# A change to a kernel

A Trainium2 kernel in raw Bass. Each change is traced through the code before it is run; then its result is given, and at the end why.

## The inputs

From the reference program:

~~~python
D_MODEL = 2048
BATCH = 1
SEQ = 256
DEPTH = 2
HEAD_DIM = 64
EPS = 1e-6
NEG = -1e30
A_WIDTH = D_MODEL // 2
A_BLOCKS = 16
A_BLOCK = A_WIDTH // A_BLOCKS
CONV_WIDTH = 4
RG_C = 8.0
B_HEADS = (D_MODEL // 2) // HEAD_DIM
B_WIDTH = B_HEADS * HEAD_DIM
DILATION_PAIRS = ((128, 1), (512, 4), (2048, 16))
EVEN_IN = 2 * A_WIDTH + 3 * B_WIDTH
EVEN_MIX = A_WIDTH + B_WIDTH
C_HEADS = D_MODEL // (2 * HEAD_DIM)
C_QK = HEAD_DIM
C_V = 2 * HEAD_DIM
ODD_IN = C_HEADS * (4 * C_QK + C_V)
ODD_MIX = C_HEADS * C_V
Q_BLOCK = 128
ROPE_THETA = 500000.0
ROT_DIM = HEAD_DIM // 4
D_FF = -(-8 * D_MODEL // (3 * 256)) * 256
N_EVEN = (DEPTH + 1) // 2
N_ODD = DEPTH // 2
kernel_name = "hybrid_rglru_dilated_diffattn_encoder"
~~~

The reference program's inputs, by name, type and shape:

~~~text
x: float32 [1, 256, 2048]
norm_mix_pre: float32 [2, 2048]
norm_mix_post: float32 [2, 2048]
norm_ffn_pre: float32 [2, 2048]
norm_ffn_post: float32 [2, 2048]
ev_w_in: float32 [1, 2048, 5120]
ev_conv_w: float32 [1, 4, 1024]
ev_conv_b: float32 [1, 1024]
ev_w_r: float32 [1, 2, 16, 64, 64]
ev_b_r: float32 [1, 2, 1024]
ev_w_i: float32 [1, 2, 16, 64, 64]
ev_b_i: float32 [1, 2, 1024]
ev_lam: float32 [1, 2, 1024]
ev_w_out: float32 [1, 2048, 2048]
od_w_in: float32 [1, 2048, 6144]
od_lam_q1: float32 [1, 64]
od_lam_k1: float32 [1, 64]
od_lam_q2: float32 [1, 64]
od_lam_k2: float32 [1, 64]
od_subln: float32 [1, 128]
od_w_out: float32 [1, 2048, 2048]
ffn_w_gate: float32 [2, 2048, 5632]
ffn_w_up: float32 [2, 2048, 5632]
ffn_w_down: float32 [2, 5632, 2048]
~~~

## The kernel

This version passes the check below. Parts that the changes do not touch are left out, as marked.

~~~python
import math
from contextlib import ExitStack
import numpy as np
import concourse.bass as bass
from concourse import mybir
F32 = mybir.dt.float32
F32R = mybir.dt.float32r
BF16 = mybir.dt.bfloat16
ALU = mybir.AluOpType
ACT = mybir.ActivationFunctionType
AX = mybir.AxisListType
P = 128
T = 256
NT = T // P
D = 2048
KC = 512
KT = KC // P
NC = D // KC
EPS = 1e-6
NEG = -1e30
HD = 64
# ... lines 22 to 27 left out
NF = DFF // KC
# ... lines 29 to 31 left out
RAW, HI, LO = 3, 4, 3
BLOCK_RAW = 5
# ... lines 34 to 36 left out
WARM_UP = 5
TILE_UNITS = 3
RG_X = 6
KEYS_SLOT = ((20, 31), (4,))
XP = T + CONV - 1
PAR = 3 * 2 * AT + (CONV + 1) * AT
C_LAM, C_BR, C_BI, C_CW, C_CB = 0, 2 * AT, 4 * AT, 6 * AT, 6 * AT + CONV * AT
HEADS_OF_GROUP = 8
SERIES = 9
class Task:
    def __init__(self, kind, b=0, layer=None, slot=None, passes=(0, 3), src=None, what=None, g=0, t=0, c=0, i=0,
                 n=0, u=0, s=0, head=0, head_free=0, v_group=0, evac=None):
        self.kind, self.b, self.layer = kind, b, layer
        self.slot, self.passes = slot, passes
        self.src, self.what = src, what
        self.g, self.t, self.c, self.i = g, t, c, i
        self.n, self.u, self.s = n, u, s
        self.head, self.head_free, self.v_group, self.evac = head, head_free, v_group, evac
        self.rope = 0
        self.hi = self.e = self.m = self.stat = self.sq = self.update = self.gained = None
        self.prev_pt = self.tok_free = self.stage_free = None
class Slot:
    def __init__(self, u, kg, n, first, last, w, cb=0, region="h", layer=0):
        self.u, self.n, self.first, self.last, self.layer = u, n, first, last, layer
        self.w, self.kg, self.cb, self.lhs = w, kg, cb, (region, kg)
        self.recurrent = w == "ev_out" and kg < 2
        self.adds, self.starts = w in ("ev_out", "od_out", "down"), w != "down" and kg == 0
        self.pre, self.early, self.mid, self.post = [], [], [], []
# ... lines 65 to 70 stand in the diff
class Body:
    def __init__(self, layer, j, index, u, n, e, m, n_head):
        self.layer, self.j, self.index, self.first = layer, j, index, j == 0
        self.base, self.e, self.m = u, e, m
        self.u = {name: u + i for i, name in enumerate(ENTRIES)}
        if self.first:
            self.u["P1"] = u - 1
        self.up, self.gate, self.down = n, n + 1, n + 2
# ... lines 79 to 84 stand in the diff
class Tail:
    def __init__(self, e, m):
        self.e, self.m = e, m
def ahead(u, lead):
    return u + 1 + min(lead, 1 + max(u, 0) // 2)
class Plan:
    def __init__(self):
        self.u = self.n = self.e = self.m = self.heads = self.ropes = 0
        self.stats = self.squares = self.updates = self.xm = 0
        self.y_gains, self.y_counts = {"pool": 0, "dve": 0}, {}
        self.source = {}
        self.ready, self.read, self.pt, self.parts = {}, {}, {}, []
        self.stat, self.update, self.squared, self.y_gained = {}, {}, {}, {}
        self.bodies = 0
        self.place, self.formed, self.heads_of = {}, {}, []
    def slot(self, w, kg, n, first, last, **where):
        self.u += 1
        return Slot(self.u - 1, kg, n, first, last, w, **where)
def mixer_slots(plan, layer):
    slots, evacs, b = [], {}, 2 * layer
    def unit(w, kg, cb, region, first, last):
        slots.append(plan.slot(w, kg, plan.n, first, last, cb=cb, region=region, layer=layer))
        plan.n += last
    if layer == 0:
        order = ([("xr", g, 2 + g) for g in range(2)] + [("gate", g, g) for g in range(2)]
                 + [(w, g, 4 + 2 * i + g) for g in range(2) for i, w in enumerate("qkv")])
        groups, w_in, w_out = 2, "ev_in", "ev_out"
    else:
        order = [(w, g, 4 * i + g) for g in range(4) for i, w in enumerate("qkv")]
        groups, w_in, w_out = 4, "od_in", "od_out"
    def put(slot, front=False, **what):
        task = Task(layer=layer, b=b, **what)
        slots[slot].post.insert(0, task) if front else slots[slot].post.append(task)
        return task
    if layer == 0:
        for kg in range(NC):
            for _, g, cb in order[:2]:
                slots.append(plan.slot(w_in, kg, plan.n + g, kg == 0, kg == NC - 1, cb=cb, region="h", layer=layer))
        plan.n += 2
    for i, (what, g, cb) in enumerate(order):
# ... lines 125 to 131 left out
        evacs[what, g] = put(s, kind="evac", what=what, g=g, n=slots[s].n, u=slots[s].u, s=s, head_free=head_free)
        if what in ("q", "k"):
            evacs[what, g].rope = plan.ropes
# ... lines 135 to 139 left out
    for (what, g), evac in evacs.items():
        if what != "v":
            for t in range(NT):
                if (what, g) == ("xr", 0):
                    slots[evac.s + 1].mid.append(Task("T", b, layer, src=what, g=g, t=t, evac=evac))
                else:
                    put(evac.s + 1 + (what in ("q", "k")), kind="T", src=what, g=g, t=t, evac=evac)
    starts = [evacs["v", g].s + 1 + 2 * (layer == 0 and g == 0) for g in range(groups)]
    for s in range(len(slots)):
        for kind, lag in (("s0", 0), ("pt", 1), ("pv", 2), ("s", 0)):
            for g, start in enumerate(starts):
                i = s - start - lag
                if 0 <= i < HEADS_OF_GROUP:
                    task = put(s, kind=kind, g=g, i=i, n=plan.heads + HEADS_OF_GROUP * g + i, v_group=evacs["v", g].n)
                    if kind == "pt" and layer == 1:
                        slots[s].early.append(Task("difference", n=task.n))
    for g, start in enumerate(starts):
        kg = g + 2 if layer == 0 else g
        last_head = plan.heads + HEADS_OF_GROUP * (g + 1) - 1
        if layer == 1:
            put(start + HEADS_OF_GROUP + 1, kind="heads", g=g)
            slots[start + HEADS_OF_GROUP + 2].early.append(Task("heads_scale", g=g))
        for t in range(NT):
# ... lines 163 to 165 left out
            task = Task("T", b, layer, src="tok", g=kg, t=t, head=last_head)
            slots[s].post.insert(t if kg == 2 else len(slots[s].post), task)
    plan.heads += HEADS_OF_GROUP * groups
    if layer == 0:
        slot_of = [(12, 17, 21, 25)[i // 2] + 2 * (i % 2) for i in range(AT)]
        for i, s in enumerate(slot_of):
            put(RG_FIRST + i, kind="rg_conv", i=i)
            put(s, kind="rg_gates", i=i)
            slots[s + 1].mid.append(Task("rg_decay", b, layer, i=i))
# ... lines 175 to 178 left out
            if i + 2 < AT:
                put(s + RAW + 1, kind="gate_weights", i=i + 2)
# ... lines 181 to 187 left out
        put(s, kind="zero_keys", i=i)
    put(len(slots) - 12, kind="gains")
    slots[-12].post[-1].b = b + 1
    return slots
def half(slot, t, after_high=(), after_low=()):
    if not after_high and not after_low:
        return [Task("half", slot=slot, t=t)]
    high, low, rest = (Task("half", slot=slot, t=t, passes=(j, j + 1)) for j in range(3))
    return [high, *after_high, low, *after_low, rest]
def hi(u):
    return Task("hi", u=u)
def lo(u):
    return Task("lo", u=u)
def add_output(slot, t):
    return [Task("add_output", slot=slot, t=t)] if slot.adds else []
def run(slots):
    tasks = []
    for s in slots:
        tasks += s.pre + half(s, 0) + s.early
        tasks += [hi(u) for u in range(max(TILE_UNITS, ahead(s.u - 1, HI_LEAD)), ahead(s.u, HI_LEAD))]
        tasks += [lo(u) for u in range(max(TILE_UNITS, ahead(s.u - 1, LO_LEAD)), ahead(s.u, LO_LEAD))]
        tasks += add_output(s, 0) + s.mid + half(s, 1) + add_output(s, 1) + s.post
    return tasks
def head_end(slots, body):
    def left(name):
        return Task("sums", 2 * body.layer + 1, body.layer, what=name)
    def ahead_of(slot, before, lead):
# ... lines 215 to 220 stand in the diff
        tasks += [hi(u) for u in ahead_of(s, before, HI_LEAD)] + [lo(u) for u in ahead_of(s, before, LO_LEAD)]
        before = s.u
        if i == len(slots) - 2:
            tasks += [left("S1"), left("S3"), left("S2"), left("S4")]
        if i == len(slots) - 1:
            tasks += [Task("form", src=body, what="P5"), hi(body.u["P5"]), lo(body.u["P5"])]
        tasks += half(s, 1) + s.post
    return tasks
def boundary_tasks(b):
    return (lambda c, t: Task("update", b, c=c, t=t), lambda c, t: Task("T", b, src="x", g=c, t=t),
            lambda c, t: Task("square", b, c=c, t=t))
def first_boundary(slots):
    square = boundary_tasks(0)[2]
    for c, s in ((2, 3), (3, 4)):
        slots[s].early += [Task("input_T", c=c), Task("input_lo", c=c)]
    slots[3].early.append(Task("load_parameters"))
    slots[4].early += [square(c, t) for c in range(2) for t in range(NT)]
    slots[5].early += [Task("input", c=c) for c in range(NC)]
    slots[5].early.append(Task("rms_x", 0))
    tile_units = [Task("tile_unit", slot=slot, u=slot.u) for slot in slots[:TILE_UNITS]]
    tasks = [task for task in run(slots) if not (task.kind == "half" and task.slot.u < TILE_UNITS)]
    def place(kind, u):
        return next(i for i, task in enumerate(tasks) if task.kind == kind and task.u == u)
    last_squares = place("hi", 7)
    tasks[last_squares:last_squares] = [square(c, t) for c in range(2, NC) for t in range(NT)]
    tasks.insert(place("evac", 6), tasks.pop(place("hi", 9)))
    tile_units.insert(2, Task("input_T", c=1))
    return tile_units + tasks
def y_tasks(b):
    return (lambda slot, t: Task("add_output", slot=slot, t=t), lambda slot, t: Task("y_square", b, slot=slot, t=t),
            lambda t: Task("rms_y", b, t=t), lambda c, t, engine="pool": Task("y_gain", b, c=c, t=t, what=engine))
def boundary(b, before, after):
# ... lines 253 to 257 left out
    tasks = [hi(u + 3)] + half(s0, 0) + [lo(u + 2)] + half(s1, 0) + half(s0, 1, [add(s1, 0), add(s0, 0)])
    tasks += [hi(u + 4), y_square(s1, 0)] + half(s2, 0, [lo(u + 3)]) + [add(s2, 0), y_square(s0, 0), add(s0, 1)]
    tasks += half(s1, 1) + half(s3, 0)
    tasks += [add(s1, 1), lo(u + 4), y_square(s2, 0), y_gain(1, 0), y_square(s0, 1), add(s3, 0), y_square(s1, 1), y_gain(0, 0), y_gain(1, 1, "dve"), y_gain(0, 1, "dve")]
    tasks += half(s2, 1, [y_square(s3, 0)]) + [rms_y(0), add(s2, 1), update(0, 0), hi(u + 5), y_square(s2, 1)]
    tasks += half(s3, 1)
    tasks += [update(1, 0), lo(u + 5), add(s3, 1), turn(0, 0), y_square(s3, 1), y_gain(2, 1), y_gain(2, 0), rms_y(1), turn(1, 0)]
    tasks += half(e, 0)
    tasks += half(f, 0, [update(0, 1), update(2, 0), hi(u + 6)], [y_gain(3, 0, "dve"), update(1, 1), turn(0, 1), square(0, 0)])
    tasks += [turn(1, 1)] + half(e, 1, [square(1, 1)])
    tasks += [update(2, 1), lo(u + 6), update(3, 0), hi(u + 7), y_gain(3, 1, "dve"), turn(2, 0), turn(2, 1), update(3, 1)]
    tasks += half(f, 1, [square(2, 0), lo(u + 7), square(2, 1)], [hi(u + 8)]) + half(g, 0, [square(1, 0)])
    tasks += [turn(3, 0), square(3, 0)] + half(g, 1)
    tasks += [turn(3, 1), square(0, 1), hi(u + 9), square(3, 1), hi(u + 10)] + half(h, 0) + [lo(u + 8)]
    tasks += half(h, 1, [Task("rms_x", b), *h.post]) + [lo(u + 9)]
    return tasks
def last_boundary(b, before):
# ... lines 275 to 278 left out
    tasks = half(s0, 0) + [hi(u + 3), lo(u + 2)] + half(s1, 0) + [add(s0, 0), y_square(s0, 0), y_gain(0, 0)]
    tasks += half(s2, 0) + [add(s1, 0), y_square(s1, 0), y_gain(1, 0)] + half(s0, 1)
    tasks += [add(s2, 0), y_square(s2, 0), y_gain(2, 0), lo(u + 3), add(s0, 1), y_square(s0, 1), y_gain(0, 1)]
    tasks += half(s1, 1) + [add(s1, 1), y_square(s1, 1), y_gain(1, 1)] + half(s3, 0) + half(s2, 1)
    tasks += [add(s3, 0), y_square(s3, 0), rms_y(0), y_gain(3, 0, "dve"), add(s2, 1), y_square(s2, 1)]
    tasks += [update(0, 0), update(1, 0), Task("store", c=0, n=2, t=0), update(2, 0), update(3, 0), Task("store", c=2, n=2, t=0)]
    tasks += half(s3, 1) + [add(s3, 1), y_square(s3, 1), y_gain(2, 1, "dve"), rms_y(1), y_gain(3, 1, "dve")]
    tasks += [update(0, 1), update(1, 1), Task("store", c=0, n=2, t=1), update(2, 1), Task("store", c=2, n=1, t=1)]
    tasks += [update(3, 1), Task("store", c=3, n=1, t=1)]
    return tasks
def number(plan, tasks):
    for task in tasks:
        if task.kind == "T":
# ... lines 292 to 295 left out
            key = {"x": ("x", task.b), "tok": ("y", task.layer)}.get(task.src, (task.src, task.layer))
            plan.ready[(*key, task.g, task.t)] = task.e
            plan.source[(*key, task.g, task.t)] = task
# ... lines 299 to 301 left out
            if task.src == "x":
                task.m = plan.xm
                task.update = plan.update.get((task.b, task.g, task.t))
# ... lines 305 to 309 left out
        elif task.kind in ("rms_x", "rms_y"):
# ... lines 311 to 313 left out
        elif task.kind in ("square", "y_square"):
            task.sq, task.update = plan.squares, plan.update.get((task.b, task.c, task.t))
            task.stat = plan.stat.get(("rms_x", task.b - 1, 0))
# ... lines 317 to 319 left out
        elif task.kind == "y_gain":
            task.sq, task.gained = plan.squared[task.b, task.c, task.t], plan.y_gains[task.what]
            plan.y_gained[task.b, task.c, task.t] = task.what, plan.y_gains[task.what]
            plan.y_gains[task.what] += 1
            plan.y_counts[task.b] = dict(plan.y_gains)
        if task.kind in ("evac", "silu"):
# ... lines 326 to 332 left out
        if task.kind in ("evac", "update", "pv", "s", "silu", "gate_up"):
            task.tok_free = [plan.read.get(("tok", t)) for t in range(NT)]
            task.stage_free = [plan.read.get(("stage", t)) for t in range(NT)]
        if task.kind == "s":
            task.prev_pt = plan.pt.get(task.n - 1)
        if task.kind == "half" and not task.slot.recurrent:
            region, kg = task.slot.lhs
            key = ("x", task.slot.b) if region == "h" else ("y", task.slot.layer)
            if region == "h" and task.slot.b == 0:
                task.m, task.hi = KT * (kg + 1), "xT"
            elif task.slot.w == "down":
                task.e, task.m = task.slot.block_e + task.t, task.slot.block_m + task.t
            else:
                turn = plan.source[(*key, kg, task.t)]
                task.e, task.m, task.hi = turn.e, turn.m, turn.src
def make_plan():
    plan, before = Plan(), None
    for layer in range(2):
        slots = mixer_slots(plan, layer)
        plan.heads_of.append(plan.heads)
        n_gate, n_up = plan.n, plan.n + 1
        head = [plan.slot(w, kg, n, kg == 0, kg == NC - 1, layer=layer)
                for w, n in (("gate", n_gate), ("up", n_up)) for kg in range(NC)]
        head[-1].u += 1
        for b, part in ((2 * layer, slots), (2 * layer + 1, head)):
            for slot in part:
                slot.b = b
        head[NC - 1].post.append(Task("silu", 2 * layer + 1, n=n_gate, u=head[NC - 1].u))
        head[-1].post += [Task("gate_up", n=n_gate, u=head[-1].u), Task("gains", 2 * layer + 2)]
        bodies = [Body(layer, j, plan.bodies + j, plan.u + len(ENTRIES) * j, plan.n + 2 + 6 * j, 0, 0, n_gate)
                  for j in range(NF - 1)]
        for body, after in zip(bodies, bodies[1:]):
# ... lines 365 to 367 left out
        plan.n += 6 * NF
        n_start = NC if before else 2 * NC
        start = boundary(2 * layer, before, slots[:NC]) if before else first_boundary(slots[:n_start])
        tasks = (start + run(slots[n_start:-NC]) + boundary(2 * layer + 1, slots[-NC:], head[:NC]) + head_end(head[NC:], bodies[0]))
        number(plan, tasks)
        plan.parts.append(Part(layer, tasks=tasks))
        for j in range(NF - 1):
            body = bodies[j]
            body.e, body.m = plan.e, plan.m
            plan.e += NT
            plan.m += NT
        plan.parts.append(Part(layer, bodies=bodies, tail=Tail(plan.e, plan.m)))
        assert plan.e % 2 == 0 and plan.n % 2 == 0
        plan.e += NT
        plan.m += NT
        for t in range(NT):
            plan.read["tok", t] = plan.e - NT + t
        before = [plan.slot("down", 0, plan.n - NC + cb, True, True, cb=cb, region="y", layer=layer) for cb in range(NC)]
        for slot in before:
            slot.block_e, slot.block_m = plan.e - NT, plan.m - NT
    tasks = last_boundary(4, before)
    number(plan, tasks)
    plan.parts.append(Part(tasks=tasks))
    place_loads(plan)
    return plan
class Place:
    def __init__(self, buf, count, free):
        self.buf, self.count, self.free = buf, count, free
# ... lines 396 to 421 stand in the diff
                weight = {"P4": "g0", "P5": "g0", "P6": "g0", "P7": "u0"}.get(name) or PLAIN.get(name, name)
                plan.place[body.u[name]] = plan.place[body.index, weight]
def trunk(nc, x, norm_mix_pre, norm_mix_post, norm_ffn_pre, norm_ffn_post,
          ev_w_in, ev_conv_w, ev_conv_b, ev_w_r, ev_b_r, ev_w_i, ev_b_i, ev_lam, ev_w_out,
          od_w_in, od_lam_q1, od_lam_k1, od_lam_q2, od_lam_k2, od_subln, od_w_out,
          ffn_w_gate, ffn_w_up, ffn_w_down, log_count, rope, identity, pre_T, x_T, out):
    plan = make_plan()
    weights = {"ev_in": [ev_w_in[0]], "ev_out": [ev_w_out[0]], "od_in": [None, od_w_in[0]],
               "od_out": [None, od_w_out[0]], "gate": ffn_w_gate, "up": ffn_w_up, "down": ffn_w_down}
    x_rows = x[0].rearrange("(t p) d -> p t d", p=P)
    out_rows = out[0].rearrange("(t p) d -> p t d", p=P)
    with ExitStack() as ctx:
        def sb(name, shape, dt=F32):
            return ctx.enter_context(nc.sbuf_tensor(name, shape, dt))
        def sem(name):
            return ctx.enter_context(nc.semaphore(name))
        raw = [sb(f"raw{i}", [P, KT, KC]) for i in range(RAW)]
        w_hi = [sb(f"w_hi{i}", [P, KT, KC], F32R) for i in range(HI)]
        w_lo = [sb(f"w_lo{i}", [P, KT, KC], F32R) for i in range(LO)]
        xs = sb("xs", [P, NT, D])
        yacc = sb("yacc", [P, NT, D])
        h_hi = sb("h_hi", [P, D // P, T], F32R)
        h_lo = sb("h_lo", [P, D // P, T], F32R)
        y_hi = sb("y_hi", [P, 2 * KT, T], F32R)
        y_lo = sb("y_lo", [P, 2 * KT, T], F32R)
        tok = sb("tok", [P, NT, KC])
        stage = sb("stage", [P, NT, KC])
        gx = sb("gx", [P, max(AT * XP, D)])
# ... lines 450 to 459 left out
        junk = sb("junk", [P, KC], BF16)
        par = sb("par", [P, PAR])
        rot = sb("rot", [P, 2, KC // HD, ROT])
# ... lines 463 to 468 left out
        with ExitStack() as attention:
            vb = [attention.enter_context(nc.sbuf_tensor(f"vb{i}", [P, NT, KC], F32)) for i in range(2)]
# ... lines 471 to 478 left out
        spare = [prob[:, :, :].rearrange("p a b -> p (a b)"), probT[:, :, :].rearrange("p a b -> p (a b)"), rgx[:, 0:KC], rgx[:, KC:2 * KC]]
# ... lines 480 to 491 left out
        halves = [part.rearrange("p (d t) -> p d t", d=2) for part in halves]
# ... lines 493 to 503 left out
        acc = [[ctx.enter_context(nc.psum_tensor(f"acc{i}{t}", [P, KC], F32)) for t in range(NT)] for i in range(2)]
# ... lines 505 to 507 left out
        landed = [sem(f"landed{i}") for i in range(BLOCK_RAW)]
# ... lines 509 to 541 left out
        s_done = sem("s_done")
# ... lines 543 to 593 left out
        def last_of(column, t):
            names = {"g": (("P2",), ("P4",)), "u": (("P3",), ())}[column][t]
            return max(names + (column + "2", column + "3"), key=ENTRIES.index)
        def first_of(column, t):
            names = {"g": (("P2",), ("P4",)), "u": (("P3",), ())}[column][t]
            return min(names + (column + "2", column + "3"), key=ENTRIES.index)
# ... lines 600 to 619 left out
        def _(sp):
            def load_tiles(u, src):
                for k in range(KT):
                    sp.dma_start(raw[u][:, k, :], src[k * P:(k + 1) * P, :]).then_inc(first_landed[u][k] if k < KT - 1 else landed[u], 16)
            def load(key, src):
                place = plan.place[key]
                for what, value in place.free:
                    sp.wait_ge(lo_done if what == "lo" else form_done, value)
                sp.dma_start(raw[place.buf][:, :, :], src.rearrange("(k p) n -> p k n", p=P)).then_inc(landed[place.buf], 16)
            def input_chunk(c):
                cols = slice(c * KC, (c + 1) * KC)
                sp.dma_start(xs[:, :, cols], x_rows[:, :, cols]).then_inc(x_in[c], 16)
            def input_T(c):
                tiles = slice(c * KT, (c + 1) * KT)
                sp.dma_start(xT[:, tiles, :], x_T.rearrange("(k p) t -> p k t", p=P)[:, tiles, :]).then_inc(xT_in[c], 16)
            def load_parameters():
                for row, src in ((C_LAM, ev_lam[0].rearrange("d (i p) -> (d i) p", p=P)),
                                 (C_BR, ev_b_r[0].rearrange("d (i p) -> (d i) p", p=P)),
                                 (C_BI, ev_b_i[0].rearrange("d (i p) -> (d i) p", p=P)),
                                 (C_CW, ev_conv_w[0].rearrange("j (i p) -> (j i) p", p=P)),
                                 (C_CB, ev_conv_b[0].rearrange("(i p) -> i p", p=P))):
                    sp.dma_start(packed[row:row + src.shape[0], :], src).then_inc(par_in, 16)
                for i, src in enumerate((od_lam_q1, od_lam_k1, od_lam_q2, od_lam_k2)):
                    sp.dma_start(lqk[:, HD * i:HD * (i + 1)], src[0].partition_broadcast(P)).then_inc(par_in, 16)
                sp.dma_start(sub_gain[:, :], od_subln[0].partition_broadcast(P)).then_inc(par_in, 16)
                sp.dma_start(logc[:, :, :], log_count.rearrange("(t p) k -> p t k", p=P)).then_inc(par_in, 16)
                sp.dma_start(ropes[:, :, :], rope.rearrange("(t p) k -> p t k", p=P)).then_inc(par_in, 16)
            def recurrence_weights(i):
                for j, w in enumerate((ev_w_r, ev_w_i)):
                    for half in range(2):
                        p0 = HD * half
                        sp.dma_start(rg_w[i % 2][p0:p0 + HD, 2 * j:2 * j + 2, p0:p0 + HD],
                                      w[0, :, 2 * i + half].rearrange("d e f -> e d f")).then_inc(rgw_in[i % 2], 16)
            def gains(b):
                if b == 1:
                    sp.wait_ge(rg_out, RG_OUT * AT)
                else:
                    sp.wait_ge(yg_pool, plan.y_counts[b - 1]["pool"])
# ... lines 658 to 663 stand in the diff
                src = weights[slot.w][slot.layer][rows, slot.cb * KC:(slot.cb + 1) * KC]
                if slot.u < TILE_UNITS:
                    load_tiles(slot.u, src)
                else:
                    load(slot.u, src)
# ... lines 669 to 674 stand in the diff
                    input_chunk(task.c)
                    if task.c == 0:
                        sp.dma_start(ident[:, :], identity).then_inc(ident_in, 16)
                elif task.kind == "input_T":
                    input_T(task.c)
                elif task.kind == "load_parameters":
                    load_parameters()
                elif task.kind == "gate_weights":
                    if task.i < 2:
                        sp.wait_ge(zero_done, 3)
                        sp.wait_ge(unit_done, 1)
                    else:
                        sp.wait_ge(gates_done, task.i - 1)
                    recurrence_weights(task.i)
                elif task.kind == "store":
                    cols = slice(task.c * KC, (task.c + task.n) * KC)
                    sp.wait_ge(upd_done, plan.update[4, task.c + task.n - 1, task.t] + 1)
                    sp.dma_start(out_rows[:, task.t, cols], xs[:, task.t, cols]).then_inc(stored, 16)
            for part in plan.parts:
                if part.tasks:
# ... lines 695 to 712 stand in the diff
        def _(act):
            def tile_hi(kt):
                act.activation(h_hi[:, kt, :], xT[:, kt, :], ACT.Copy, scale=pre[:, 0, kt:kt + 1]).then_inc(xT_hi, 1)
            def tile_unit(u):
                for k in range(KT):
                    act.wait_ge(first_landed[u][k] if k < KT - 1 else landed[u], 16)
                    act.activation(w_hi[u][:, k, :], raw[u][:, k, :], ACT.Copy).then_inc(hi_done if k == KT - 1 else first_hi, 1)
                    if u == 0 and k:
                        act.wait_ge(x0_in[k], 16)
                        tile_hi(k)
                    elif u == 2:
                        act.wait_ge(xT_in[1], 16)
                        tile_hi(KT + k)
            def chunk_hi(c):
                act.wait_ge(xT_in[c], 16)
                for kt in range(c * KT, (c + 1) * KT):
                    tile_hi(kt)
            def hi(u, formed=0):
                place = plan.place[u]
                if formed:
                    act.wait_ge(form_done, formed)
                else:
                    act.wait_ge(landed[place.buf], 16 * place.count)
                if u >= HI:
                    act.wait_ge(unit_done, u - HI + 1)
                act.activation(w_hi[u % HI][:, :, :], raw[place.buf][:, :, :], ACT.Copy).then_inc(hi_done, 1)
            def square(task):
# ... lines 740 to 751 left out
                act.activation(junk[:, :], src[:, task.t, c * KC:(c + 1) * KC], ACT.Square,
# ... lines 753 to 756 left out
            def evac(task):
                slot, n = task.n % 2, task.n
                for t in range(NT):
# ... lines 760 to 762 left out
                    if task.what == "v":
# ... lines 764 to 770 left out
                    func = ACT.Gelu_apprx_tanh if task.what == "gate" else ACT.Copy
# ... lines 772 to 779 left out
            def transposed(task):
# ... lines 781 to 788 left out
                if task.src == "gate":
# ... lines 790 to 802 left out
            def keys_transposed(task):
                t0, src = task.t * P, tp[task.e % 2]
                act.wait_ge(keys_zero, 3 if task.layer else task.g + 1)
                for m in range(2):
                    rows = slice(HD * m, HD * (m + 1))
                    ins = act.activation(keys[task.g % 2][rows, :, m, t0:t0 + P], src[rows, :, :], ACT.Copy)
# ... lines 809 to 825 left out
            def prob_transposed(task):
# ... lines 827 to 832 left out
                cols = 2 * T if task.layer == 0 else T
                act.activation(flat_pt[:, 0:cols], flat_tp[:, 0:cols], ACT.Copy).then_inc(tp_free[task.e % 2], 1)
# ... lines 835 to 853 left out
            def gates(i):
# ... lines 855 to 859 left out
                r, gate_i, a, tanh = [buf[i % 2] for buf in (rg_r, rg_i, rg_a, rg_t)]
# ... lines 861 to 876 left out
            def task_of(task):
# ... lines 878 to 881 left out
                elif task.kind == "hi":
                    hi(task.u, plan.formed.get(task.u, 0))
                elif task.kind == "sums":
                    left_high(task.what, task.layer)
                elif task.kind == "tile_unit":
                    tile_unit(task.u)
# ... lines 888 to 917 left out
            def left_high(name, layer):
                act.wait_ge(left_sum, LEFT.index(name) + 1 + len(LEFT) * layer)
                act.activation(left_hi[name], spare_of[name].rearrange("p (k c) -> p k c", k=KT), ACT.Copy).then_inc(left_hi_done, 1)
            def stage_wait(body, t):
                if body.first:
                    wait_acc(act, body.head_up, t)
                else:
                    act.wait_ge(tok_ready[t], body.index)
            def block(body):
                def high(name):
                    hi(body.u[name], body.form.get(name, 0))
                def high_next(name):
                    u = body.base + len(ENTRIES) + ENTRIES.index(name)
                    hi(u, body.next.form.get(name, 0) if body.next else 0)
                def copy_first():
                    act.wait_ge(unit_done, body.u["P1"] + 1)
                    if body.first:
                        act.wait_ge(left_lo_done, len(LEFT) * (body.layer + 1))
                    act.activation(spare[0], product1, ACT.Copy).then_inc(copied[0], 1)
                def copy_fifth():
                    act.wait_ge(unit_done, body.u["P5"] + 1)
                    if body.first:
                        act.wait_ge(left_lo_done, len(LEFT) * (body.layer + 1))
                    else:
                        act.wait_ge(tok_ready[1], body.index)
                    act.activation(spare[3], product5, ACT.Copy).then_inc(copied[1], 1)
                def silu_low():
                    wait_acc(act, body.gate, 0)
                    stage_wait(body, 0)
                    act.activation(stage[:, 0, :], spare[0], ACT.Silu, scale=rstd_x[:, 0:1]).then_inc(silu_done[0], 1)
                def silu_high():
                    wait_acc(act, body.gate, 1)
                    stage_wait(body, 1)
                    act.activation(stage[:, 1, :], spare[2], ACT.Silu, scale=rstd_x[:, 1:2]).then_inc(silu_done[1], 1)
                high("P3")
# ... lines 953 to 956 left out
                high("P2")
                high("P7")
                high("P4")
# ... lines 960 to 977 left out
            for part in plan.parts:
                if part.tasks:
                    for task in part.tasks:
                        task_of(task)
                    continue
                for body in part.bodies:
                    block(body)
                block_hi(part.tail)
        @block.tensor
        def _(pe):
# ... lines 988 to 991 left out
            def tile_unit(slot):
                u, n = slot.u, slot.n
                for k in range(KT):
                    for j, (a, w) in enumerate(((1, w_hi[u]), (1, w_lo[u]), (0, w_hi[u]))):
# ... lines 996 to 1004 left out
                        for t in range(NT):
                            mm = pe.matmul(acc[n][t][:, :], operand(slot.lhs, a, k, t), w[:, k, :],
                                           start=slot.first and k == 0 and j == 0, stop=False)
                            if k == KT - 1 and j == 2:
                                mm.then_inc(unit_done if t else half_done, 1)
            def product(u, n, lhs, first, last, t, passes=(0, 3), high=None, low=None):
                hi_tile, lo_tile = w_hi[u % HI], w_lo[u % LO]
                for j in range(*passes):
                    a, w = ((1, hi_tile), (1, lo_tile), (0, hi_tile))[j]
                    if j == 0:
                        pe.wait_ge(hi_done, u + 1)
                        if first and n >= 2:
# ... lines 1017 to 1023 left out
                    for k in range(KT):
                        mm = pe.matmul(acc[n % 2][t][:, :], operand(lhs, a, k, t), w[:, k, :],
                                       start=first and k == 0 and j == 0, stop=last and k == KT - 1 and j == 2)
                if passes[1] == 3:
# ... lines 1028 to 1039 left out
            def rows(kg, t):
                return [b[:, kg * KT:(kg + 1) * KT, t * P:(t + 1) * P] for b in (h_hi, h_lo)]
            def first_product(body):
                single(body.u["P1"], product1, *rows(0, 0), True, True)
# ... lines 1044 to 1051 left out
            def task_of(task):
                if task.kind == "half":
                    slot = task.slot
                    if slot.recurrent:
                        pe.wait_ge(rg_out, RG_OUT * KT * (slot.kg + 1))
                        product(slot.u, slot.n, slot.lhs, slot.first, slot.last, task.t, task.passes)
                        return
                    if task.hi == "xT":
                        product(slot.u, slot.n, slot.lhs, slot.first, slot.last, task.t, task.passes, high=(xT_hi, task.m - 1),
# ... lines 1061 to 1063 left out
                    product(slot.u, slot.n, slot.lhs, slot.first, slot.last, task.t, task.passes, high=high,
                            low=(tp_free[task.e % 2], task.e // 2 + 1))
                elif task.kind == "T":
                    if task.e == 0:
                        pe.wait_ge(ident_in, 16)
                    if task.src == "x":
                        pe.wait_ge(upd_done, task.update + 1)
                        src = xs[:, :, task.g * KC:(task.g + 1) * KC]
# ... lines 1072 to 1089 left out
                elif task.kind == "tile_unit":
                    tile_unit(task.slot)
# ... lines 1092 to 1107 left out
                elif task.kind == "s0":
# ... lines 1109 to 1128 left out
                    mm.then_inc(s_done, 1)
# ... lines 1130 to 1159 left out
            for part in plan.parts:
                if part.tasks:
                    for task in part.tasks:
# ... lines 1163 to 1167 left out
                def open_bank(body, name, column, t):
                    if name == first_of(column, t):
                        n = body.gate if column == "g" else body.up
# ... lines 1171 to 1175 left out
                def dense(body, name):
                    u, kg, column = body.u[name], int(name[1]), name[0]
                    n = body.gate if column == "g" else body.up
                    for t in range(NT):
                        product(u, n, ("h", kg), open_bank(body, name, column, t), name == last_of(column, t), t)
                def formed(body, name, bank, rows_of, start, stop):
                    left = {"P5": "S1", "P6": "S2", "P7": "S3", "P3": "S4"}.get(name)
                    if left:
                        if body.first:
                            pe.wait_ge(left_lo_done, len(LEFT) * body.layer + LEFT.index(left) + 1)
                        rows_of = (left_hi[left], left_lo[left])
                    single(body.u[name], bank, *rows_of, start, stop)
                def down(body, j):
                    for t in range(NT):
                        product(body.u[f"d{j}"], body.down + j, ("y", 0), True, True, t,
                                high=None if j else (t_hi, body.m + t + 1), low=None if j else (tp_free[t], body.e // 2 + 1))
                def block(body):
                    def turn():
                        for t in range(NT):
                            if body.first:
                                down_operand(body.e, t, (acc_free[body.head_up % 2][t], body.head_up // 2 + 1))
                            else:
                                down_operand(body.e, t, (tok_ready[t], body.index))
                    if not body.first:
                        turn()
                    for name in ENTRIES:
                        if name == "P1":
                            if not body.first:
                                pe.wait_ge(copied[0], body.index)
                                first_product(body)
                        elif name == "P5":
                            if not body.first:
                                pe.wait_ge(copied[1], body.index)
                            formed(body, name, product5, None, True, True)
                            if body.first:
                                turn()
                        elif name == "P6":
                            pe.wait_ge(acc_free[1][1], body.gate // 2)
                            formed(body, name, acc[1][1][:, :], None, True, True)
                        elif name == "P7":
                            pe.wait_ge(acc_free[0][1], body.up // 2)
                            formed(body, name, acc[0][1][:, :], None, True, True)
                        elif name == "P2":
                            formed(body, name, acc[1][0][:, :], rows(1, 0), open_bank(body, name, "g", 0), name == last_of("g", 0))
                        elif name == "P4":
                            formed(body, name, acc[1][1][:, :], rows(1, 1), open_bank(body, name, "g", 1), name == last_of("g", 1))
                        elif name == "P3":
                            formed(body, name, acc[0][0][:, :], None, open_bank(body, name, "u", 0), name == last_of("u", 0))
                        elif name[0] == "d":
                            down(body, int(name[1]))
                        else:
                            dense(body, name)
                for body in part.bodies:
                    block(body)
                for t in range(NT):
                    down_operand(part.tail.e, t, (tok_ready[t], part.bodies[-1].index + 1))
        @block.vector
        def _(dve):
# ... lines 1234 to 1237 left out
            def tile_unit(u):
# ... lines 1239 to 1251 left out
            def lo(u):
# ... lines 1253 to 1255 left out
                dve.tensor_tensor(w_lo[u % LO][:, :, :], raw[plan.place[u].buf][:, :, :],
                                  w_hi[u % HI][:, :, :].bitcast(F32), ALU.subtract).then_inc(lo_done, 1)
            def form(body, name):
                def weight(which):
                    place = plan.place[body.index, which]
                    dve.wait_ge(landed[place.buf], 16 * place.count)
                    return raw[place.buf][:, :, :]
                g0 = raw[plan.place[body.index, "g0"].buf][:, :, :]
                if name == "P5":
                    up = weight("u0")
                    dve.tensor_tensor(g0, up, g0, ALU.subtract).then_inc(form_done, 1)
                elif name == "P6":
                    dve.tensor_tensor(g0, weight("u1"), g0, ALU.subtract).then_inc(form_done, 1)
                elif name == "P7":
                    up = weight("u0")
                    dve.tensor_tensor(up, weight("u1"), up, ALU.subtract).then_inc(form_done, 1)
                else:
                    dve.tensor_tensor(g0, weight("g1"), g0, ALU.subtract).then_inc(form_done, 1)
# ... lines 1274 to 1276 left out
            def left_low(name, layer):
                dve.wait_ge(left_hi_done, LEFT.index(name) + 1 + len(LEFT) * layer)
# ... lines 1279 to 1299 left out
            def update(task):
# ... lines 1301 to 1304 left out
                cols = slice(task.c * KC, (task.c + 1) * KC)
                r = xs[:, task.t, cols]
                dve.scalar_tensor_tensor(r, yacc[:, task.t, cols], rstd_y[:, task.t:task.t + 1], r,
                                         ALU.mult, ALU.add).then_inc(upd_done, 1)
            def y_gain(task):
                dve.wait_ge(sq_done, task.sq)
                dve.wait_ge(gain_in, 16 * task.b)
                cols = slice(task.c * KC, (task.c + 1) * KC)
                y = yacc[:, task.t, cols]
                dve.tensor_tensor(y, y, post_gain[:, cols], ALU.mult).then_inc(yg_dve, 1)
            def add_output(n, u, cb, start, t):
                wait_product(dve, u, t)
                y, a = yacc[:, t, cb * KC:(cb + 1) * KC], acc[n % 2][t][:, :]
# ... lines 1318 to 1321 left out
            def softmax(task):
                n = task.n
                dve.wait_ge(s_done, n + 1)
# ... lines 1325 to 1378 left out
            def decay(i):
                r, a, t = [buf[i % 2] for buf in (rg_r, rg_a, rg_t)]
# ... lines 1381 to 1384 left out
            def scan(i):
                k = RG_SCAN * i
                gate_i, a, t = [buf[i % 2] for buf in (rg_i, rg_a, rg_t)]
# ... lines 1388 to 1405 left out
            def task_of(task):
# ... lines 1407 to 1413 left out
                elif task.kind == "y_gain" and task.what == "dve":
# ... lines 1415 to 1417 left out
                elif task.kind == "lo":
                    lo(task.u)
                elif task.kind == "form":
                    form(task.src, task.what)
                elif task.kind == "sums":
                    left_low(task.what, task.layer)
                elif task.kind == "tile_unit":
                    tile_unit(task.u)
# ... lines 1426 to 1498 left out
            def block(body):
                def low(name):
                    lo(body.u[name])
                def low_next(name):
                    lo(body.base + len(ENTRIES) + ENTRIES.index(name))
                def form_next(name):
                    if body.next:
                        form(body.next, name)
                def second():
                    dve.wait_ge(unit_done, body.u["P6"] + 1)
                    dve.wait_ge(copied[0], body.index + 1)
                    if not body.first:
                        dve.wait_ge(spread, 2 * body.index)
                    dve.tensor_tensor(spare[1], acc[1][1][:, :], spare[0], ALU.add).then_inc(sum_done, 1)
                def third():
                    dve.wait_ge(unit_done, body.u["P7"] + 1)
                    dve.wait_ge(sum_done, body.sum["S2"])
                    dve.tensor_tensor(spare[2], acc[0][1][:, :], spare[1], ALU.add).then_inc(sum_done, 1)
                def corner(column, t, other, out):
                    n = body.gate if column == "g" else body.up
                    wait_last(dve, body, column, t)
                    if (column, t) != ("g", 0):
                        dve.wait_ge(spread, 2 * body.index + (1 if (column, t) == ("u", 0) else 2))
                    dve.tensor_tensor(out, acc[n % 2][t][:, :], other, ALU.add).then_inc(acc_free[n % 2][t], 1)
                def gated(t):
                    wait_acc(dve, body.up, t)
                    dve.wait_ge(silu_done[t], body.index + 1)
# ... lines 1526 to 1528 left out
                def add(j):
                    for t in range(NT):
                        add_output(body.down + j, body.u[f"d{j}"], j, body.first, t)
                form(body, "P6")
                low("P3")
                low("P6")
                low("g2")
                form(body, "P7")
                second()
                low("P2")
                form(body, "P4")
                low("P7")
                low("P4")
# ... lines 1542 to 1572 left out
        def _(pool):
# ... lines 1574 to 1580 left out
            def y_gain(task):
                pool.wait_ge(sq_done, task.sq)
                pool.wait_ge(gain_in, 16 * task.b)
                cols = slice(task.c * KC, (task.c + 1) * KC)
                y = yacc[:, task.t, cols]
                pool.tensor_tensor(y, y, post_gain[:, cols], ALU.mult).then_inc(yg_pool, 1)
            def rotate(task):
                for t in range(NT):
# ... lines 1589 to 1598 left out
                    def per_head(a, b):
                        return table[:, :, a:b].broadcast_to([P, KC // HD, b - a])
# ... lines 1601 to 1630 left out
            def zero_keys(task):
                if task.layer == 1:
                    pool.wait_ge(s_done, HEADS_OF_GROUP)
# ... lines 1634 to 1638 left out
            def task_of(task):
                if task.kind == "y_gain" and task.what == "pool":
# ... lines 1641 to 1643 left out
                elif task.kind == "evac" and task.what in ("q", "k"):
# ... lines 1645 to 1649 left out
                elif task.kind == "sums" and task.what == LEFT[0]:
# ... lines 1651 to 1658 left out
            def left_sums(b, layer):
# ... lines 1660 to 1667 left out
                pool.wait_ge(pv_done, plan.heads_of[layer])
# ... lines 1669 to 1681 left out
            def spreads(body):
                pool.wait_ge(copied[1], body.index + 1)
                pool.wait_ge(sum_done, body.sum["S3"])
                pool.tensor_tensor(spare[1], spare[1], spare[3], ALU.add).then_inc(spread, 1)
                pool.wait_ge(spread, 2 * body.index + 1)
# ... lines 1687 to 1705 left out
def kernel(**inputs):
# ... lines 1707 to 1716 left out
    args = [nc.dram_tensor(f"in_{n}", a.shape, mybir.dt.from_np(a.dtype), kind="ExternalInput").ap()
            for n, a in arrays.items()]
    args.append(nc.dram_tensor("out_0", arrays["x"].shape, F32, kind="ExternalOutput").ap())
    trunk(nc, *args)
    result = run_bass_kernel_spmd(nc, [{f"in_{n}": a for n, a in arrays.items()}], core_ids=[0])
    return result.results[0]["out_0"]
~~~

## The check

Each version is built for the chip and then run in the instruction-level simulator with its race detector on. The run must end, and the outputs must be finite and agree with the reference within bounds. A version can fail by a data race, a semaphore race, a deadlock, NaN or inf, wrong values, a read of memory that it has not written, or a refusal by the build. The simulator fills memory that was never written with NaN and refuses most reads of bytes that still belong to an earlier tile. The race detector takes semaphore waits and drains, with what follows from them, as order. Queue order serves between TensorE's matmuls and transposes, except in the row-tile case below; on another engine it does not order a compute instruction's write after an earlier compute instruction's read, whatever the distance. It also counts as data races, when nothing orders them, two engines on one PSUM bank and 32-partition quadrant, reads included; two matmuls from different row tiles of one tiling mode into one bank and quadrant; and two Pool instructions in which different Q7 cores both read or both write the same 16 partitions, the cores being counted from each operand's start partition. A wait on an engine's compute instruction covers its earlier compute instructions. Most reads of SBUF or PSUM bytes last written under another tensor's name are refused, padding included.

## Change 1, to the kernel above

~~~diff
--- before.py
+++ after.py
@@ -65,6 +65,8 @@
         self.b = self.block_e = self.block_m = None
 ENTRIES = ("P1", "P5", "P3", "P6", "g2", "P2", "P7", "P4", "u3", "g3", "u2", "d0", "d1", "d2", "d3")
 LOADS = ("u1", "u0", "g0", "g2", "g1", "u3", "g3", "u2", "d0", "d1", "d3", "d2")
+EARLY = ("g0", "u0")
+EARLY_LEAD = 3.5
 FORMS = ("P5", "P6", "P7", "P4")
 SUMS = ("S2", "S3")
 PLAIN = {"P1": "g0", "P2": "g1", "P3": "u1"}
@@ -79,6 +81,8 @@
         self.head_up, self.next = n_head + 1, None
         self.form = {name: len(FORMS) * index + i + 1 for i, name in enumerate(FORMS)}
         self.sum = {name: len(SUMS) * index + i + 1 for i, name in enumerate(SUMS)}
+def loads_of(body):
+    return tuple(name for name in LOADS if not (body.first and name in EARLY))
 class Part:
     def __init__(self, layer=0, tasks=None, bodies=None, tail=None):
         self.layer, self.tasks, self.bodies, self.tail = layer, tasks, bodies, tail
@@ -215,6 +219,8 @@
         return range(ahead(before, lead), min(ahead(slot.u, lead), body.u["P5"]))
     tasks, before = [], slots[0].u - 1
     for i, s in enumerate(slots):
+        if i == 0:
+            tasks += [Task("early_load", src=body, what=name) for name in EARLY]
         if i == len(slots) - 1:
             tasks.append(Task("first_product", src=body))
         tasks += half(s, 0)
@@ -396,26 +402,29 @@
 def place_loads(plan):
     count, free, age = [0] * BLOCK_RAW, [()] * BLOCK_RAW, list(range(BLOCK_RAW))
     order = 0
-    def take(key, buffers, released):
+    def take(key, buffers, released, later=0):
         nonlocal order
         buf = min(buffers, key=lambda i: age[i])
         count[buf] += 1
         plan.place[key] = Place(buf, count[buf], free[buf])
         free[buf] = released
         order += 1
-        age[buf] = BLOCK_RAW + order
+        age[buf] = BLOCK_RAW + order + later
+    def released(body, name):
+        lo_of = {entry: ("lo", u + 1) for entry, u in body.u.items()}
+        form_of = {entry: ("form", n) for entry, n in body.form.items()}
+        return {"g0": (lo_of["P4"],), "u0": (lo_of["P7"],), "u1": (lo_of["P3"], form_of["P7"]),
+                "g1": (lo_of["P2"], form_of["P4"])}.get(name) or (lo_of[name],)
     age[3:] = [-2, -1]
     for part in plan.parts:
         for task in part.tasks or ():
-            if task.kind == "tile_unit" or task.kind == "half" and task.t == 0 and task.passes[0] == 0:
+            if task.kind == "early_load":
+                take((task.src.index, task.what), range(RAW, BLOCK_RAW), released(task.src, task.what), EARLY_LEAD)
+            elif task.kind == "tile_unit" or task.kind == "half" and task.t == 0 and task.passes[0] == 0:
                 take(task.slot.u, range(RAW), (("lo", task.slot.u + 1),))
         for body in part.bodies or ():
-            lo_of = {name: ("lo", u + 1) for name, u in body.u.items()}
-            form_of = {name: ("form", n) for name, n in body.form.items()}
-            released = {"g0": (lo_of["P4"],), "u0": (lo_of["P7"],), "u1": (lo_of["P3"], form_of["P7"]),
-                        "g1": (lo_of["P2"], form_of["P4"])}
-            for name in LOADS:
-                take((body.index, name), range(BLOCK_RAW), released.get(name) or (lo_of[name],))
+            for name in loads_of(body):
+                take((body.index, name), range(BLOCK_RAW), released(body, name))
             for name in FORMS:
                 plan.formed[body.u[name]] = body.form[name]
             for name in ENTRIES:
@@ -658,6 +667,14 @@
                     sp.wait_ge(yg_dve, plan.y_counts[b - 1]["dve"])
                 post = norm_mix_post[b // 2] if b % 2 else norm_ffn_post[b // 2 - 1]
                 sp.dma_start(post_gain, post.partition_broadcast(P)).then_inc(gain_in, 16)
+            def block_load(body, name):
+                cols, rows = slice((body.j + 1) * KC, (body.j + 2) * KC), slice(body.j * KC, (body.j + 1) * KC)
+                k = int(name[1])
+                if name[0] == "d":
+                    src = weights["down"][body.layer][rows, k * KC:(k + 1) * KC]
+                else:
+                    src = weights["gate" if name[0] == "g" else "up"][body.layer][k * KC:(k + 1) * KC, cols]
+                load((body.index, name), src)
             def load_slot(slot):
                 block = NF - 1 if slot.w == "down" else slot.kg
                 rows = slice(block * KC, (block + 1) * KC)
@@ -669,6 +686,10 @@
             def task_of(task):
                 if task.kind == "tile_unit" or task.kind == "half" and task.t == 0 and task.passes[0] == 0:
                     load_slot(task.slot)
+                elif task.kind == "early_load":
+                    if task.what == EARLY[0]:
+                        sp.wait_ge(s_done, plan.heads_of[task.src.layer])
+                    block_load(task.src, task.what)
                 elif task.kind == "gains":
                     gains(task.b)
                 elif task.kind == "input":
@@ -695,18 +716,8 @@
                     for task in part.tasks:
                         task_of(task)
                     continue
-                wg, wu, wd = (weights[w][part.layer] for w in ("gate", "up", "down"))
-                def block_load(body, name):
-                    cols, rows = slice((body.j + 1) * KC, (body.j + 2) * KC), slice(body.j * KC, (body.j + 1) * KC)
-                    k = int(name[1])
-                    if name[0] == "d":
-                        src = wd[rows, k * KC:(k + 1) * KC]
-                    else:
-                        src = (wg if name[0] == "g" else wu)[k * KC:(k + 1) * KC, cols]
-                    load((body.index, name), src)
-                sp.wait_ge(s_done, plan.heads_of[part.layer])
                 for body in part.bodies:
-                    for name in LOADS:
+                    for name in loads_of(body):
                         block_load(body, name)
             sp.wait_ge(stored, 16 * 5)
         @block.scalar
~~~

### Trace

1. The hunks, in order.
 - Constants `EARLY = ("g0", "u0")` and `EARLY_LEAD = 3.5` are added.
 - `loads_of(body)` drops g0 and u0 from `LOADS` for a first body, leaving ten names.
 - `head_end` gains two `early_load` tasks at `i == 0`, before `half(s, 0)` of the first of its four slots.
 - `place_loads`: `take` gets `later`, which raises the age stored for a buffer. `released` becomes a function. Early loads are limited to `range(RAW, BLOCK_RAW)`, which is raw[3] and raw[4].
 - SP: `block_load` moves out of the part loop, with the `weights` lookup inlined.
 - SP `task_of`: `early_load` waits on `s_done` before g0, then loads.
 - SP part loop: the `s_done` wait goes, and the loop runs over `loads_of(body)`.

2. Are the names legal when used? The `Body` constructor fills `body.u` and `body.form`, and `make_plan` builds the bodies before `head_end(head[NC:], bodies[0])`. `released(body, name)` reads only these two. `body.layer` and `body.j` exist, and `weights["gate"]` and `weights["up"]` are indexed by layer as before. The source columns are `(j+1)*KC`, rows `k*KC`, as in the removed function. This closes.

3. Can the early DMA overwrite attention data that is still in use? The lines that define raw[3] and raw[4] are left out. The removed wait was `sp.wait_ge(s_done, plan.heads_of[part.layer])`. The new one is the same value for `task.src.layer`, 16 for layer 0 and 48 for layer 1 (16 + 4 groups of 8), and it precedes both early loads on SP. The old position also stood behind the loads of the four up slots, so other waits might have been lost. Before the early load, SP has issued the load of head[3] into a rotation of three buffers, so it has waited `lo_done` for head[0]. In `boundary`, `lo(u + 4)` stands after the last mixer slots have begun, and the attention tasks come from `run(slots[n_start:-NC])` before it. Nothing printed shows a lost order. The overlay itself cannot be settled from the printed lines.

4. Does the head find its operands? The `form` of P5 at `i == len(slots) - 1` waits `landed` of u0 through `weight("u0")`. hi of P1 waits `landed` of g0, since `PLAIN` maps P1 to g0. Both are now loaded earlier, and each has its own `landed[buf]` with its own count. This closes.

5. The ages, by hand. Let N be `order` before the early loads, and write each age less `BLOCK_RAW`.
 - g0: order N+1, age N+1+3.5 = N+4.5, in layer 0 in raw[3] (age -2 was least).
 - u0: order N+2, age N+5.5, in layer 0 in raw[4].
 - The four up slots take from `range(RAW)`. Each has one `half` with `t == 0` and `passes[0] == 0`. Call the buffers a, b, c in order of age: head[4] takes a at N+3, head[5] b at N+4, head[6] c at N+5, head[7] a again at N+6.
 The five ages at the start of the first body are: b N+4, g0's buffer N+4.5, c N+5, u0's buffer N+5.5, a N+6.

6. The first body's loads, over all five buffers, by `min(buffers, key=lambda i: age[i])`.
 - u1: least is b at N+4. Its free condition is `("lo", head[5].u + 1)`, which the head meets. b becomes N+7.
 - g2: least is g0's buffer at N+4.5. Its `free` is what `released(body, "g0")` returned: `(lo_of["P4"],)`, that is `lo_done >= body.u["P4"] + 1` of this same body. The buffer becomes N+8, with count 2 in layer 0.
 - g1: least is c, N+5, freed by the lo of head[6].
 - u3: u0's buffer at N+5.5, freed by lo of P7.
 - g3: a at N+6, and so on.
 In the old order g2 was behind u1, u0 and g0 and took a buffer left over from the head slots, so it did not depend on P4.

7. Is lo of P4 reachable without g2? SP runs `load`: `sp.wait_ge(lo_done ..., value)` and only then `dma_start` for g2. With base u of the body, `ENTRIES` numbers P5 u+1, P3 u+2, P6 u+3, g2 u+4, P2 u+5, P7 u+6, P4 u+7. The value is u+8.
 The DVE block issues `form(body, "P6")`, `low("P3")`, `low("P6")`, `low("g2")`, `form(body, "P7")`, `second()`, `low("P2")`, `form(body, "P4")`, `low("P7")`, `low("P4")`. The head supplies lo up to P5 (with P1 before it). After `low("P6")`, `lo_done` stands at u+4. It needs four more lows after that, with g2's first and P4's last.

8. Can `low("g2")` run without the DMA? `lo` subtracts `w_hi[u % HI]` from `raw[plan.place[u].buf]`. Its own waits are left out, but the high part comes from ACT's `hi`, which has printed `act.wait_ge(landed[place.buf], 16 * place.count)` for an unformed unit. g2 is not in `FORMS`, so that is the branch taken. For layer 0 that is landed[3] >= 32, while only the g0 DMA has raised it, to 16. ACT therefore cannot make g2's high part. `hi_done` cannot reach g2's number until it does.
 PE is held too: `dense` calls `product`, which has `pe.wait_ge(hi_done, u + 1)` for g2. Even if the unseen wait of `lo` were weaker, `form(body, "P4")` waits `landed` of g1, and SP issues g1 only after g2. So `low("P4")`, which follows it on DVE, cannot be reached. The cycle is SP waits lo of P4, DVE waits g1 (and g2's high part), and both wait on SP.

9. Could another path raise `lo_done` to u+8? Only `lo` and the startup tiles raise it in the printed code, in unit order. The `low_next` calls for the following body are in or after left-out lines behind `low("P4")` in the block's stream. The printed prefix of the DVE block fixes the order up to P4. No other path is seen.

10. Remaining places. For layer 1, `early_load` draws raw[3] and raw[4] in age order. Its ages come out the same relative to the four up slots, so g2 would again take g0's buffer. The stop in layer 0 comes first. Later bodies load all twelve names and are not reached.

11. Weighing. The early overlay of raw[3] and raw[4] is guarded by the moved `s_done` wait, and a race there is only possible through unseen lines. The age given by 3.5 is decisive on every schedule: it puts g0's buffer second in line, so the g2 load waits for P4's low part, which stands behind g2 on DVE and behind g1 on SP. The forecast is that SP, ACT, DVE and PE stop in the first block of layer 0 and the run hangs.

Verdict before the run: it deadlocks (chance of passing: 4 in 100).

### Result

The version deadlocked.

~~~text
DeadlockException: Deadlock detected!
simulate(): machine quiescent with 5 timeline(s) still parked — deadlock:
  Core 0: SP waits for DVE, DVE waits for ACT, ACT waits for SP.
  Core 0: SP is stuck at I-259 (DMACopy, kernel.py:637): lo_done (Sem127) is 68 and must be >= 72. DVE I-17753 (TensorTensor, kernel.py:1267) would add 1, but comes 1 instruction after I-17752, where DVE is stuck; 375 more instructions would add to it.
  Core 0: DVE is stuck at I-17752 (EventSemaphore, just before kernel.py:1267): hi_done (Sem126) is 68 and must be >= 69. ACT I-1686 (Activation, kernel.py:749) would add 1, but comes 1 instruction after I-1685, where ACT is stuck; 375 more instructions would add to it.
  Core 0: ACT is stuck at I-1685 (EventSemaphore, just before kernel.py:749): landed3 (Sem103) is 16 and must be >= 32. SP I-259 (DMACopy, kernel.py:637) would add 16, but SP is stuck at it; 47 more instructions would add to it.
  Core 0: PE is stuck at I-6519 (EventSemaphore, just before kernel.py:1036): hi_done (Sem126) is 68 and must be >= 69. ACT I-1686 (Activation, kernel.py:749) would add 1, but comes 1 instruction after I-1685, where ACT is stuck; 375 more instructions would add to it.
  Core 0: PL is stuck at I-21134 (EventSemaphore, just before kernel.py:1696): copied1 (Sem195) is 0 and must be >= 1. ACT I-1720 (Activation, kernel.py:954) would add 1, but comes 23 instructions after I-1685, where ACT is stuck; 19 more instructions would add to it.
~~~

## Trying a fix

Steps 6 to 8 found it: SP at `lo_done` 68 of 72, ACT at `landed3` 16 of 32, DVE and PE at `hi_done` 68 of 69. g2, then g1, must get c and a (N+5, N+6), so `EARLY_LEAD` must put g0's age above N+6.

~~~diff
--- before.py
+++ after.py
@@ -67,5 +67,5 @@
 LOADS = ("u1", "u0", "g0", "g2", "g1", "u3", "g3", "u2", "d0", "d1", "d3", "d2")
 EARLY = ("g0", "u0")
-EARLY_LEAD = 3.5
+EARLY_LEAD = 5.5
 FORMS = ("P5", "P6", "P7", "P4")
 SUMS = ("S2", "S3")
~~~

g0's buffer now ages N+6.5 and u0's N+7.5. u1, g2 and g1 take b, c and a; u3 takes g0's, g3 takes u1's, u2 takes u0's. Only u3 then waits for P4's low part, and its own low part follows P4's. A lead of 4.5 would still strand g1. The new risks are a left-out wait that needs u3 before P4, and a race over the early-loaded buffers that the hang hid; both look small. Chance of passing: 86 in 100.

The patched version passed the check.

The pass shows that P4's low part is reached without `u3`, and that no race the detector sees was hidden behind the hang; it was not run on a chip. The patch cures the fault and keeps both early loads. In a layer's first block `u3` waited for P3's low part and P7's form before the change, and now waits for P4's low part. "above N+6" is too strict: at a lead of 5 the tie goes to a, the lower index.

## Why change 1 failed

The rule comes from SP's code, where `load` waits before it issues and holds every later load: a queue cannot wait for work that needs the DMA held by that wait or a later one on the same queue. Before the change g0 was loaded with the block, so its buffer came round only after `g2` and `g1` had theirs. A chip would hang too: the Trainium skill's page "Debugging Trainium Hangs" names unsatisfiable semaphore waits as a cause.

The trace in hindsight. The forecast of a hang was right. Steps 6 to 8 decided it and hold; Pool was parked as well.

Step 9's "Only `lo` and the startup tiles raise it" rested partly on left-out lines, since the body of DVE's `tile_unit` and the `low_next` calls are not printed; the hang shows that nothing else came to the rescue. Step 3's overlay order also rested on left-out lines; the patched version keeps the early loads in both layers, and its run found no race there. Step 10's repeat in layer 1 was not run with the lead of 3.5.

To carry over. When a change to load order or buffer age gives a load a new buffer, check that the release it waits for can be reached without that load or any later load on the same queue.
